# A change to a kernel

A Trainium2 kernel in Tile. Each change is traced through the code before it is run; then its result is given, and at the end why.

## The inputs

From the reference program:

~~~python
D_MODEL = 1024
BATCH = 1
SEQ = 1024
DEPTH = 2
DEC_BATCH = 1
DEC_SEQ = 256
PAST_LEN = 128
HEAD_DIM = 64
A_HEADS = 4
A_VDIM = 2 * HEAD_DIM
B_HEADS = 4
C_HEADS = 4
MEM_TOKENS = 256
GRID_W = 64
NA_ROWS = 8
NA_COLS = 16
T5_BUCKETS = 32
T5_MAX_DIST = 128
Q_BLOCK = 128
D_FF = 2816
CONV_WIDTH = 3
EPS = 1e-6
A_QK = A_HEADS * HEAD_DIM
A_V = A_HEADS * A_VDIM
B_W = B_HEADS * HEAD_DIM
C_W = C_HEADS * HEAD_DIM
MIX_WIDTH = A_V + B_W + C_W
IN_SPLITS = (A_QK, A_QK, A_QK, A_QK, A_V, B_W, B_W, B_W, C_W)
IN_WIDTH = 4 * A_QK + A_V + 3 * B_W + C_W
kernel_name = 'hymba_diff_natten_mem_encoder'
_drawn_inputs = setup_inputs
def setup_inputs(seed: int = 0) -> dict:
    key = jax.random.key(seed)
    ks = jax.random.split(key, 32)
    nrm = jax.random.normal
    f32 = jnp.float32
    def gain(k, shape):
        return 1.0 + 0.02 * nrm(k, shape, f32)
    return {
        'x_prompt': nrm(ks[0], (BATCH, SEQ, D_MODEL), f32),
        'x_sample': nrm(ks[1], (DEC_BATCH, DEC_SEQ, D_MODEL), f32),
        'mem_prompt': nrm(ks[2], (BATCH, MEM_TOKENS, D_MODEL), f32),
        'mem_sample': nrm(ks[3], (DEC_BATCH, MEM_TOKENS, D_MODEL), f32),
        'norm1_g': gain(ks[4], (DEPTH, D_MODEL)),
        'w_in': nrm(ks[5], (DEPTH, D_MODEL, IN_WIDTH), f32) * D_MODEL ** -0.5,
        'qn_a': gain(ks[6], (DEPTH, HEAD_DIM)),
        'kn_a': gain(ks[7], (DEPTH, HEAD_DIM)),
        'lam_q1': 0.1 * nrm(ks[8], (DEPTH, HEAD_DIM), f32),
        'lam_k1': 0.1 * nrm(ks[9], (DEPTH, HEAD_DIM), f32),
        'lam_q2': 0.1 * nrm(ks[10], (DEPTH, HEAD_DIM), f32),
        'lam_k2': 0.1 * nrm(ks[11], (DEPTH, HEAD_DIM), f32),
        'subln_g': gain(ks[12], (DEPTH, A_VDIM)),
        'rel_bias': 0.5 * nrm(ks[13], (T5_BUCKETS, A_HEADS), f32),
        'qn_b': gain(ks[14], (DEPTH, HEAD_DIM)),
        'kn_b': gain(ks[15], (DEPTH, HEAD_DIM)),
        'na_bias': 0.5 * nrm(ks[16], (DEPTH, B_HEADS, 2 * NA_ROWS - 1, 2 * NA_COLS - 1), f32),
        'mem_g': gain(ks[17], (DEPTH, D_MODEL)),
        'w_mem_kv': nrm(ks[18], (DEPTH, D_MODEL, 2 * C_W), f32) * D_MODEL ** -0.5,
        'qn_c': gain(ks[19], (DEPTH, HEAD_DIM)),
        'kn_c': gain(ks[20], (DEPTH, HEAD_DIM)),
        'w_out': nrm(ks[21], (DEPTH, MIX_WIDTH, D_MODEL), f32) * MIX_WIDTH ** -0.5,
        'norm2_g': gain(ks[22], (DEPTH, D_MODEL)),
        'w_up': nrm(ks[23], (DEPTH, D_MODEL, 2 * D_FF), f32) * D_MODEL ** -0.5,
        'conv_w': nrm(ks[24], (DEPTH, CONV_WIDTH, 2 * D_FF), f32) * CONV_WIDTH ** -0.5,
        'conv_b': 0.01 * nrm(ks[25], (DEPTH, 2 * D_FF), f32),
        'w_down': nrm(ks[26], (DEPTH, D_FF, D_MODEL), f32) * D_FF ** -0.5,
    }
def setup_inputs(seed=0):
    import zlib
    import numpy as np
    out = dict(_drawn_inputs(seed))
    spreads = {}
    factors = {'qn_a': 4.185,
     'kn_a': 4.14,
     'lam_q1': 2.99,
     'subln_g': 3.866,
     'qn_b': 8.0,
     'kn_b': 8.0,
     'mem_g': 8.0,
     'qn_c': 8.0,
     'kn_c': 8.0,
     'norm2_g': 3.002,
     'conv_b': 5.872}
    for name, (base, spread) in spreads.items():
        noise = np.random.default_rng([zlib.crc32(name.encode()), seed]).standard_normal(out[name].shape)
        drawn = base * np.exp(spread * noise) if base else spread * noise
        out[name] = __import__('jax').numpy.asarray(drawn.astype(out[name].dtype))
    for name, factor in factors.items():
        out[name] = (out[name] * factor).astype(out[name].dtype)
    return out
~~~

## The kernel

This version passes the check below. Parts that the changes do not touch are left out, as marked.

~~~python
import itertools
import math
from contextlib import ExitStack
import numpy as np
import concourse.bass as bass
import concourse.tile as tile
from concourse import mybir
from concourse._compat import with_exitstack
F32 = mybir.dt.float32
F32R = mybir.dt.float32r
I32 = mybir.dt.int32
AF = mybir.ActivationFunctionType
# ... lines 13 to 18 left out
KD = 8
NFF = 22
# ... lines 21 to 26 left out
G_FF = 28
G_MEM = G_FF + 3 * NFF
NG = G_MEM + 4
V_N1, V_N2, V_NM, V_QK, V_SUB, V_CONV = 0, 16, 32, 48, 60, 62
# ... lines 31 to 33 left out
CH = ((256, 4, 0, 0), (512, 2, 0, 2), (512, 2, 512, 6))
# ... lines 35 to 56 left out
):
# ... lines 58 to 63 left out
    pool = ctx.enter_context(tc.tile_pool(name="slots", bufs=NSLOT))
# ... lines 65 to 67 left out
    pp1 = ctx.enter_context(tc.tile_pool(name="pp1", bufs=4, space=PSUM))
    dram = ctx.enter_context(tc.tile_pool(name="scratch", bufs=1, space=DRAM))
    def slot(shape=(1024,), dt=F32, n="s"):
# ... lines 71 to 78 left out
        return pp1.tile([128, *shape], F32, tag="p1", name=nm(n))
# ... lines 80 to 121 left out
    for l in range(L):
# ... lines 123 to 127 left out
        order += [(l, G_FF), (l, G_FF + 1)]
        for j in range(1, NFF + 1):
            up = [(l, G_FF + 3 * j + i) for i in range(2)] if j < NFF else []
            if j == NFF - 1:
                up.reverse()
            order += up[:1] + [(l, G_FF + 3 * j - 1)] + up[1:]
# ... lines 134 to 151 left out
    def w_ahead(n_split, n_load):
        while ws["sp"] < min(ws["gt"] + n_split, len(order)):
            w_split()
        while ws["ld"] < min(ws["sp"] + n_load, len(order)):
            w_load()
    def w_get(l, g, n_split=1, n_load=2):
        i = ws["gt"]
        assert order[i] == (l, g), (order[i], l, g)
        while ws["sp"] <= i:
            w_split()
        ws["gt"] += 1
        w_ahead(n_split, n_load)
        return hls.pop(i)
# ... lines 165 to 176 left out
    def norm_sq(acc, t, i):
        s = slot(t.shape[1:], n="sq")
        act(out=flat(s), in_=flat(t), func=AF.Square)
        def half(x):
            a = x.shape[1] // 2
            dve.tensor_tensor(out=x[:, 0:a], in0=x[:, 0:a], in1=x[:, a:2 * a], op=OP.add)
            return x[:, 0:a]
        def add():
            x = s
            if t.shape[1] == 4 or i == 3:
                x = half(s)
            if not acc:
                acc.append(x)
            else:
                (pol if now else dve).tensor_tensor(out=acc[0], in0=acc[0], in1=x, op=OP.add)
                if t.shape[1] == 4 or i == 2:
                    acc[0] = half(acc[0])
        now = i == 1 and t.shape[1] == 2
        if now:
            add()
        return (lambda: None) if now else add
    def norm_a(xt):
        acc = []
        for i, t in enumerate(xt):
            norm_sq(acc, t, i)()
        return acc
    def norm_root(acc, T, r=None):
        nt = T // 128
        ps = P1(n="pn")
        x = acc[0][:, 0]
# ... lines 207 to 219 left out
    def norm_parts(xt, st, T, g0, hs, ls, every=4):
        rs = []
        def tile(i):
            def f():
                t = xt[i]
# ... lines 225 to 233 left out
                hs.append(h)
                ls.append(lo)
            return f
        return [lambda: rs.append(norm_spread(st(), T))] + [tile(i) for i in range(len(xt))]
    def norm_stat(acc, T, rs):
        nt = T // 128
        st = norm_root(acc, T, rs)
# ... lines 241 to 248 left out
    def gain_tile(t, i, g0, hs, ls, beside=False):
        a = t.shape[1]
        h, lo = slot(t.shape[1:], F32R, n="hh"), slot(t.shape[1:], F32R, n="hl")
        g = [vcol(g0 + a * i + j) for j in range(a)]
        if beside:
            y = slot(t.shape[1:], n="xg")
            for j in range(a):
                act(out=y[:, j], in_=t[:, j], func=AF.Copy, scale=g[j])
            copy(flat(h), flat(y))
            pol.tensor_tensor(out=flat(lo), in0=flat(y), in1=f32(flat(h)), op=OP.subtract)
        else:
            for j in range(a):
                act(out=h[:, j], in_=t[:, j], func=AF.Copy, scale=g[j])
            for j in range(a):
                dve.scalar_tensor_tensor(out=lo[:, j], in0=t[:, j], scalar=g[j], in1=f32(h[:, j]),
                                         op0=OP.mult, op1=OP.subtract)
        hs.append(h)
        ls.append(lo)
    def gain_split(xt, g0):
        hs, ls = [], []
        for i, t in enumerate(xt):
            gain_tile(t, i, g0, hs, ls)
# ... lines 271 to 325 left out
    def lambdas():
# ... lines 327 to 331 left out
        dve.tensor_reduce(out=e[:, 0:4], in_=pr.rearrange("p a b c -> p (a b) c"), op=OP.add, axis=AX.X)
# ... lines 333 to 377 left out
    def mem_norm(l):
# ... lines 379 to 383 left out
        def sq():
            d["acc"] = norm_a(d["mt"])
        def stat():
            d["spread"] = norm_stat(d["acc"], 512, rsx[:, l, 10:14])
# ... lines 388 to 390 left out
    def mem_products(l, due):
# ... lines 392 to 394 left out
        for i in range(2):
            wh, wl = w_view(w_get(l, G_MEM + i, 2, 2), 8)
# ... lines 397 to 400 left out
            sq.append(qk_square(ps, 512))
        g = [w_view(w_get(l, G_MEM + 2 + i, 2, 2), 4) for i in range(2)]
# ... lines 403 to 434 left out
    def load_x(src, c):
        T, a, _, i0 = CH[c]
        ts = []
        for i in range(KD // a):
            t = slot((a, T), n="x")
            dma(out=flat(t), in_=src[i0 + i])
            ts.append(t)
# ... lines 442 to 445 left out
    def v_units(l, u, g, H, c):
# ... lines 447 to 450 left out
        def unit(tp):
            ps = []
            def f():
                ps.append(P1((2, 256), n="pv"))
                for t in range(2):
                    for k in range(KD):
                        wh, wl = g[k // 4]
                        t1 = 128 * (2 * tp + t)
                        ah, al = fk(H[0], c, k)[:, t1:t1 + 128], fk(H[1], c, k)[:, t1:t1 + 128]
# ... lines 460 to 462 left out
            def e():
                if not vt:
                    vt.append(slot((4, 256), n="vt"))
# ... lines 466 to 473 left out
    def v_get(l, u):
        return [w_view(w_get(l, 2 * u + i, 0 if u != 1 else 1, 1), 4) for i in range(2)]
    def v_begin(l, H):
        g = v_get(l, 2)
        units = v_units(l, 2, g, H, 0)
        units[0][0]()
        early[l] = (g, units)
    def projections(l, H, er, hook):
# ... lines 482 to 484 left out
        def due(at, f):
            later.append((at, next(count), f))
# ... lines 487 to 497 left out
        for c in range(3):
            for i, u in enumerate(us):
                if len(g) == i:
                    g.append(v_get(l, u))
                hook("v", 2 * c + i)
                units = v_units(l, u, g[i], H, c) if c or i or not begun else begun[1]
# ... lines 504 to 517 left out
        for i, (name, p, kind) in enumerate(COLS):
# ... lines 519 to 523 left out
            wh, wl = w_view(w_get(l, G_COL + i, 2 if i == 13 else 1, 2), 8)
            z = slot(n="z")
            grp["z"].append(z)
            for c in (1, 0, 2):
                T, _, t0, _ = CH[c]
                ps = P1(n="pc")
                for k in range(KD):
                    mm3(ps[:, :T], wh[:, k], wl[:, k], fk(H[0], c, k), fk(H[1], c, k), k == 0, k == KD - 1)
# ... lines 532 to 571 left out
        for c in range(3):
            hook("v", 8 + c)
            for k, (f, e) in enumerate(v_units(l, 1, g, H, c)):
# ... lines 575 to 592 left out
    def pipe(steps, filler):
        ticks = {}
        for t, st in enumerate(steps):
            for place, lag, f in st:
                ticks.setdefault(t + lag, []).append((place, t, f))
# ... lines 598 to 609 left out
    def softmax4(st, src, p):
        dve.tensor_reduce(out=st[:, 0:4], in_=src, op=OP.min, axis=AX.X)
        for i in range(4):
            expo(p[:, i], src[:, i], st[:, i:i + 1], st[:, 4 + i:5 + i])
    def panel_step(qk, bias, v_ap, osb):
        d = {}
        def s0():
# ... lines 617 to 628 left out
            dve.tensor_reduce(out=st[:, 0:4], in_=src, op=OP.min, axis=AX.X)
# ... lines 630 to 652 left out
    def c_steps(l, osb, S):
# ... lines 654 to 687 left out
        for p in range(2):
# ... lines 689 to 691 left out
            for qb in range(0, 8, 2):
# ... lines 693 to 695 left out
                st.append(panel_step(qk, None, v_ap(0), lambda p=p, qb=qb: osb[6 + p][0][:, qb:qb + 2, :]))
# ... lines 697 to 699 left out
            st.append(panel_step(qk, None, v_ap(1), lambda p=p: osb[6 + p][1]))
            out.append((prep(p), st))
        return out
    def b_step(i, p, osb, S):
# ... lines 704 to 711 left out
        def s0():
# ... lines 713 to 715 left out
            for hd in range(2):
# ... lines 717 to 728 left out
                d["p"].append(s)
# ... lines 730 to 733 left out
        def s1():
            d["at"] = []
            for hd in range(2):
# ... lines 737 to 746 left out
                d["at"].append(at)
            if nkt == 5:
                for hd in range(2):
                    dve.tensor_copy(d["at"][hd][0:64, 4], p5[0:64, hd])
# ... lines 751 to 762 left out
    def b_steps(l, osb, S):
        def prep(p):
            r = {}
            cp = dve.tensor_copy if p else copy
            def load(hd, i):
                def f():
# ... lines 769 to 778 left out
                    if i == 0:
# ... lines 780 to 784 left out
                        S["bt", p].append((bt, bi))
# ... lines 786 to 788 left out
            def split(hd, i):
                def f():
                    t = r.pop((hd, i))
                    if i == 0:
# ... lines 793 to 795 left out
                        S["bs", p].append(sp)
# ... lines 797 to 803 left out
        for p in range(2):
# ... lines 805 to 812 left out
            out.append((prep(p), st))
        return out
    def a_step(l, h, qb, osb, S):
# ... lines 816 to 818 left out
        def half(c):
            st = d["st"]
            H = S["a", h]
            q, (kh, kl) = H["q"][c], H["k"][c]
# ... lines 823 to 826 left out
            d["p"].append(p)
            m, bl = st[:, c:c + 1], st[:, 2 + c:3 + c]
            ml, mr = st[:, 4 + c:5 + c], st[:, 6 + c:7 + c]
            if hi < 1024:
                dve.tensor_reduce(out=mr, in_=ps[:, hi:], op=OP.min, axis=AX.X)
            if lo:
                dve.tensor_reduce(out=ml, in_=ps[:, :lo], op=OP.min, axis=AX.X)
# ... lines 834 to 872 left out
    def a_sample(l, h, osb, S):
        d = {}
        def s0():
            st = stats()
            H = S["a", h]
            sp, kl, tb = H["sp"], H["skl"], S["tb"][h // 2][:, h % 2]
# ... lines 879 to 916 left out
    def a_prep(l, h, osb, S):
        p, r0 = h // 2, 64 * (h % 2)
        H = S["a", h] = {"q": [None, None], "k": [None, None]}
        r = {}
        cp = copy if h else dve.tensor_copy
        def load_s():
# ... lines 923 to 935 left out
            H["vs"] = vs
        def split_s():
# ... lines 938 to 942 left out
            H.update(sp=sp, skl=kl)
        def load(n):
            def f():
                if n == "q1":
                    H["va"] = slot((8, 128), n="va")
                    dma(out=H["va"], in_=vd[l][p][2:10, :, 128 * (h % 2):128 * (h % 2) + 128].rearrange("t p n -> p t n"))
# ... lines 949 to 951 left out
        def split(n):
            def f():
# ... lines 954 to 956 left out
                H[n[0]][int(n[1]) - 1] = x[0] if n[0] == "q" else x
# ... lines 958 to 995 left out
    def out_pieces(l, stage, MIX, X, src):
# ... lines 997 to 999 left out
        def piece(gi, c, m0, nm_):
            T, a, _, i0 = CH[c]
            def f():
                if gi not in hold:
                    hold[gi] = [x.rearrange("p (m k n) -> p m k n", m=nmc, k=len(ks)) for x in w_get(l, G_OUT + g0 + gi, 1, 1)]
# ... lines 1005 to 1012 left out
                if X[c][m // a] is None:
                    X[c][m // a] = slot((a, T), n="x")
                    dma(out=flat(X[c][m // a]), in_=src[i0 + m // a])
                x = X[c][m // a][:, m % a:m % a + nm_]
# ... lines 1017 to 1024 left out
                if stage < 2 and (m + nm_) % a == 0:
                    xt, i = X[c][m // a], i0 + m // a
                    X[c][m // a] = None
                    stores.append(lambda: dma(out=xd[i], in_=flat(xt)))
# ... lines 1029 to 1031 left out
        for gi in range(n):
            for c in range(3):
                for m0 in range(0, nmc, 2 if c == 0 else 1):
                    pieces.append((gi, c, piece(gi, c, m0, 2 if c == 0 else 1)))
        return pieces
    def ff_up(H, w):
        wh, wl = w_view(w, 8)
        z = {}
        def piece(c, k0, k1):
            def f():
# ... lines 1042 to 1049 left out
                for k in range(k0, k1):
                    mm3(o, wh[:, k], wl[:, k], fk(H[0], c, k), fk(H[1], c, k), k == 0, k == KD - 1)
# ... lines 1052 to 1056 left out
    def ff_conv(l, t, z, a, s):
        w0, w1, w2, b = [vcol(V_CONV + (l * 44 + t) * 4 + i) for i in range(4)]
        out = []
        for acc, c, n in ((a, 1, 1024), (s, 0, 256)):
            def src(c=c):
                return z[0][:, :256] if c == 0 else flat(z[1])
            def f(acc=acc, n=n, src=src):
                act(out=acc, in_=src(), func=AF.Identity, scale=w1, bias=b)
                dve.scalar_tensor_tensor(out=acc[:, 1:n], in0=src()[:, 0:n - 1], scalar=w0, in1=acc[:, 1:n],
                                         op0=OP.mult, op1=OP.add)
            def g(acc=acc, n=n, src=src):
                dve.scalar_tensor_tensor(out=acc[:, 0:n - 1], in0=src()[:, 1:n], scalar=w2, in1=acc[:, 0:n - 1],
# ... lines 1069 to 1071 left out
    def ff_act(av, sv, ag, sg, au, silu=False):
        out = []
        for a, g, n in ((av, ag, 1024), (sv, sg, 256)):
# ... lines 1075 to 1082 left out
            out.append(f)
# ... lines 1084 to 1104 left out
    def ff_down(X, *parts):
        out = []
        for c in range(3):
            T, a, t0, _ = CH[c]
            def step(c, m0, n, T=T, a=a, t0=t0):
                def f():
# ... lines 1111 to 1117 left out
                    x = X[c][m0 // a][:, m0 % a:m0 % a + n]
# ... lines 1119 to 1123 left out
    def layer(l, H, er, hook, tail):
        S = {"tb": [None, None]}
# ... lines 1126 to 1143 left out
        projections(l, H, er, hk)
        mark(nc, f"att{l}")
        MIX = [[[None] * (KD // CH[c][1]) for c in range(3)] for _ in range(2)]
        X = [[None] * (KD // CH[c][1]) for c in range(3)]
# ... lines 1148 to 1150 left out
        for h in range(4):
            steps.append(a_sample(l, h, osb, S))
            steps += [a_step(l, h, qb, osb, S) for qb in range(8)]
        at = {}
        def on(t, f):
            at.setdefault(t, []).append(f)
# ... lines 1157 to 1171 left out
        add(t_a + 3, lambda: [(2600, f) for _, _, f in out_pieces(l, 0, MIX, X, xin if l == 0 else xd)])
# ... lines 1173 to 1186 left out
        add(ta[2] + 6, lambda: [(1300, f) for _, _, f in out_pieces(l, 1, MIX, X, xd)])
        last = {}
        def drop():
# ... lines 1190 to 1194 left out
            last["p"] = out_pieces(l, 2, MIX, X, xd)
# ... lines 1196 to 1219 left out
        def nb(c):
            H2[0][c], H2[1][c] = [], []
            return norm_parts(X[c], lambda: st[c], CH[c][0], V_N2 + 8 * l, H2[0][c], H2[1][c], 4)
        def nr(c):
            st[c] = norm_root(st[c], CH[c][0])
        w_ahead(2, 1)
        for c in (1, 2):
            for i in range(len(X[c])):
                X[c][i] = slot((CH[c][1], CH[c][0]), n="x")
                dma(out=flat(X[c][i]), in_=xd[CH[c][3] + i])
        roots(2, 6, 10)()
        scale((2, 2), (3, 2), eng=None)()
        fin = [f for _, f in done((2, 2), (3, 2))]
        n1, n2, n0 = nb(1), nb(2), nb(0)
        at = {5: fin[:1], 6: fin[1:], 10: [lambda: nr(1)], 13: n1[:2], 14: n1[2:3],
              15: [lambda: w_ahead(2, 1)] + n1[3:4], 17: n1[4:]}
        i = 0
        adds = []
        for c in (1, 2, 0):
            mine = [f for _, cc, f in pcs if cc == c]
            st[c] = []
            per = len(mine) // len(X[c])
            for k, f in enumerate(mine):
                f()
                while adds:
                    adds.pop()()
                if k % per == per - 1:
                    adds.append(norm_sq(st[c], X[c][k // per], k // per))
                for g in at.get(i, ()):
                    g()
                i += 1
        MIX = None
        mark(nc, f"ffn{l}")
        pend = []
        def flush(k=1):
            for _ in range(k):
                if pend:
                    pend.pop(0)()
        au_prev, dn = None, []
        for j in range(NFF):
            t0 = G_FF + 3 * j
            end = j == NFF - 1
            av, sv = slot(n="av"), small()
            if end:
                break
            pv, zv = ff_up(H2, w_get(l, t0, 1, 1))
            if j == 0:
                pg, zg = ff_up(H2, w_get(l, t0 + 1, 1, 1))
                cv = ff_conv(l, j, zv, av, sv)
                for f in pv[:1] + [lambda: nr(2)] + pv[1:2] + adds + pv[2:4] + pg[:1] + n2[:3] + \
                        pg[1:2] + [lambda: nr(0)] + n2[3:4] + pg[2:3] + n2[4:] + pg[3:4]:
                    f()
                for f in pv[4:5] + n0 + pv[5:8] + cv[:2] + pg[4:8] + pv[8:] + cv[2:] + pg[8:]:
                    f()
            else:
                for i, f in enumerate(pv):
                    f()
                    flush(1)
                cv = ff_conv(l, j, zv, av, sv)
                pend += cv
                wd = w_get(l, G_FF + 3 * (j - 1) + 2, 1, 1)
                dn = ff_down(X, (wd, au_prev))
                pg, zg = ff_up(H2, w_get(l, t0 + 1, 1, 1))
                for i, f in enumerate(pg):
                    f()
                    flush(1)
                    for _ in range(2):
                        if dn:
                            dn.pop(0)()
            ag, sg = slot(n="ag"), small()
            au_prev = {}
            pend += ff_conv(l, 22 + j, zg, ag, sg) + ff_act(av, sv, ag, sg, au_prev)
        pg, zg = ff_up(H2, w_get(l, t0 + 1, 1, 1))
        for f in pg[8:] + pg[:8]:
            f()
            flush(1)
        ag, sg = slot(n="ag"), small()
        cv = ff_conv(l, 22 + j, zg, ag, sg)
        pend += cv[2:] + [lambda: act(out=sg, in_=sg, func=AF.Silu)] + cv[:2] + [lambda: act(out=ag, in_=ag, func=AF.Silu)]
        wd = w_get(l, t0 - 1, 1, 1)
        dn = ff_down(X, (wd, au_prev))[:12]
        pv, zv = ff_up(H2, w_get(l, t0, 1, 1))
        au = {}
        cv, ac = ff_conv(l, j, zv, av, sv), ff_act(av, sv, ag, sg, au, True)
        for i, f in enumerate(pv[8:] + pv[:8]):
            f()
            if i == 1:
                pend += cv[2:] + ac[1:]
            flush(1)
# ... lines 1309 to 1315 stand in the diff
        for i, f in enumerate(late[:4]):
            flush(1)
            f()
            tail(X, 0, i)
            if dn:
                dn.pop(0)()
        for f in dn:
            f()
        for i, f in enumerate(late[4:]):
            f()
            tail(X, 1 + i // 8, i % 8)
    with tc.manual_schedule():
        dma(out=vc, in_=vec)
        X = [[]]
        for k in range(2):
            t = slot((4, 256), n="x")
            dma(out=flat(t), in_=xin[k])
            X[0].append(t)
            w_load()
        prologue()
        to_sel = constants()
        w_ahead(0, 4)
        X += [load_x(xin, c) for c in (1, 2)]
        state = {}
        def fresh():
            state["H"] = [[[] for _ in range(3)] for _ in range(2)]
            state["er"], state["spread"] = slot(n="er"), {}
            state["acc"] = [[] for _ in range(3)]
        def stat1(c, l):
            T, _, t0, _ = CH[c]
            b0 = (0, 2, 6)[c]
            state["spread"][c] = norm_stat(state["acc"][c], T, rsx[:, l, b0:b0 + T // 128])
        def rows(c):
            state["spread"].pop(c)(state["er"], ROW[c])
        def tables(what, i, l):
            if what == "v":
                if i == 0:
                    state["mem"] = mem_norm(l)
                if i in (0, 3, 4, 5):
                    state["mem"][(0, 3, 4, 5).index(i)]()
                if i == 3 or i == 5:
                    w_ahead(i // 2, 1)
            if what == "stat":
                stat1(i, l)
            if what == "col" and i == 0:
                na_rows(l)
            if what == "col" and 6 <= i < 10:
                na_load(l, i - 6)
            if what == "col" and 8 <= i < 12:
                na_mask(l, i - 8)
            if what == "col" and i in (1, 2, 3):
                rows(i - 1)
        def hook0(what, i):
            if what == "v" and i < 3:
                c = i
                if c:
                    for k, t in enumerate(X[c]):
                        gain_tile(t, k, V_N1, state["H"][0][c], state["H"][1][c])
                state["acc"][c] = norm_a(X[c])
            if (what, i) == ("col", 3):
                lambdas()
                t5_load()
            if (what, i) == ("col", 5):
                t5_table()
            tables(what, i, 0)
# ... lines 1381 to 1386 stand in the diff
                        dma(out=yout[CH[c][3] + i // 2], in_=flat(X[c][i // 2]))
                    return
                if (c, i) == (0, 0):
# ... lines 1390 to 1400 stand in the diff
                        v_begin(l + 1, state["H"])
            return tail
        def hook1(what, i):
            tables(what, i, 1)
        fresh()
        for l in range(L):
            if l == 0:
                for k, t in enumerate(X[0]):
                    gain_tile(t, k, V_N1, state["H"][0][0], state["H"][1][0])
                    w_split(dve)
                to_sel()
            layer(l, state["H"], state["er"], (hook0, hook1)[l], make_tail(l))
def _layout(inputs):
    a = {k: np.asarray(v) for k, v in inputs.items()}
    f = np.float32
    def feat(xp, xs):
        out = np.empty((10, 128, 1024), f)
        xs = xs.T.reshape(2, 4, 128, 256).transpose(0, 2, 1, 3)
        out[0:2] = xs.reshape(2, 128, 1024)
        for c in range(2):
            xc = xp[512 * c:512 * c + 512].T.reshape(4, 2, 128, 512).transpose(0, 2, 1, 3)
            out[2 + 4 * c:6 + 4 * c] = xc.reshape(4, 128, 1024)
        return out
    xin = feat(a["x_prompt"][0], a["x_sample"][0])
    mem = np.concatenate([a["mem_prompt"][0], a["mem_sample"][0]], 0)
    memin = mem.T.reshape(4, 2, 128, 512).transpose(0, 2, 1, 3).reshape(4, 128, 1024)
    def col(w, c):
        return w[:, c:c + 128].reshape(8, 128, 128).transpose(1, 0, 2).reshape(128, 1024)
    def vunit(w, c):
        return w[:, c:c + 256].reshape(2, 4, 128, 256).transpose(0, 2, 1, 3).reshape(2, 128, 1024)
    gran = np.empty((L, NG, 128, 1024), f)
    for l in range(L):
        wi = a["w_in"][l]
        for u, c in enumerate((1024, 1280, 2048)):
            gran[l, 2 * u:2 * u + 2] = vunit(wi, c)
        base = {"q1": 0, "q2": 256, "k1": 512, "k2": 768, "qb": 1536, "kb": 1792, "qc": 2304}
        for i, (name, p, _) in enumerate(COLS):
            gran[l, G_COL + i] = col(wi, base[name] + 128 * p)
        wo = a["w_out"][l].reshape(8, 128, 8, 128)
        for g0, n, nmc, ks in OUT_ST:
            for g in range(n):
                w = wo[list(ks)][:, :, g * nmc:g * nmc + nmc]
                gran[l, G_OUT + g0 + g] = w.transpose(1, 2, 0, 3).reshape(128, 1024)
        for j in range(NFF):
            gran[l, G_FF + 3 * j] = col(a["w_up"][l], 128 * j)
            gran[l, G_FF + 3 * j + 1] = col(a["w_up"][l], 2816 + 128 * j)
            gran[l, G_FF + 3 * j + 2] = a["w_down"][l][128 * j:128 * j + 128]
        gran[l, G_MEM] = col(a["w_mem_kv"][l], 0)
        gran[l, G_MEM + 1] = col(a["w_mem_kv"][l], 128)
        gran[l, G_MEM + 2:G_MEM + 4] = vunit(a["w_mem_kv"][l], 256)
    vec = np.zeros((128, VEC_W), f)
    for l in range(L):
        vec[:, V_N1 + 8 * l:V_N1 + 8 * l + 8] = a["norm1_g"][l].reshape(8, 128).T
        vec[:, V_N2 + 8 * l:V_N2 + 8 * l + 8] = a["norm2_g"][l].reshape(8, 128).T
        vec[:, V_NM + 8 * l:V_NM + 8 * l + 8] = a["mem_g"][l].reshape(8, 128).T
        for i, n in enumerate(("qn_a", "kn_a", "qn_b", "kn_b", "qn_c", "kn_c")):
            vec[:, V_QK + 6 * l + i] = np.tile(a[n][l], 2)
        vec[:, V_SUB + l] = a["subln_g"][l]
        for t in range(44):
            o = V_CONV + (l * 44 + t) * 4
            vec[:, o:o + 3] = a["conv_w"][l][:, 128 * t:128 * t + 128].T
            vec[:, o + 3] = a["conv_b"][l][128 * t:128 * t + 128]
    lamv = np.stack([a["lam_q1"], a["lam_q2"], a["lam_k1"], a["lam_k2"]])
    cst = np.zeros((128, CST_W), f)
    cst[:, C_ID:C_ID + 128] = np.eye(128)
    cst[:, C_ONE:C_ONE + 128] = 1.0
    cols = np.arange(64)
    lo = np.clip(cols - 8, 0, 48)
    win = (cols[None, :] >= lo[:, None]) & (cols[None, :] < lo[:, None] + 16)
    cst[:, C_MASK:C_MASK + 64] = np.tile(np.where(win, 0.0, BIG), (2, 1))
    for i in range(4):
        for hd in range(2):
            cst[64 * hd:64 * hd + 64, C_SUM + 70 + hd] = 1.0
            for r in (0, 32, 64, 96):
                cst[r + 2 * i + hd, C_BC + 128 * i + 64 * hd:C_BC + 128 * i + 64 * hd + 64] = 1.0
    onehot = np.zeros((32, 512), f)
    for n in range(512):
        rp = n - 255
        m = abs(rp)
        b = m if m < 8 else 7 + sum(m >= t for t in (8, 12, 16, 23, 32, 46, 64, 91))
# ... lines 1481 to 1485 left out
def kernel(**inputs):
# ... lines 1487 to 1493 left out
    for name in _INS:
        x = np.ascontiguousarray(laid[name])
        arrays[f"in_{name}_dram"] = x
        args.append(nc.dram_tensor(f"in_{name}_dram", x.shape, _mybir.dt.from_np(x.dtype), kind="ExternalInput").ap())
    args.append(nc.dram_tensor("out_0_dram", (10, 128, 1024), F32, kind="ExternalOutput").ap())
# ... lines 1499 to 1506 left out
~~~

## The check

Each version is built for the chip and then run in the instruction-level simulator with its race detector on. The run must end, and the outputs must be finite and agree with the reference within bounds. A version can fail by a data race, a semaphore race, a deadlock, NaN or inf, wrong values, a read of memory that it has not written, or a refusal by the build. The simulator fills memory that was never written with NaN and refuses most reads of bytes that still belong to an earlier tile. Tile gives a tile its slot at its first write; tiles of one tag take their slots in the order in which the code first writes them, while other ready work may be reordered; a deadlock over slots is found when the kernel is built. The race detector takes semaphore waits and drains, with what follows from them, as order. Queue order serves between TensorE's matmuls and transposes, except in the row-tile case below; on another engine it does not order a compute instruction's write after an earlier compute instruction's read, whatever the distance. It also counts as data races, when nothing orders them, two engines on one PSUM bank and 32-partition quadrant, reads included; two matmuls from different row tiles of one tiling mode into one bank and quadrant; and two Pool instructions in which different Q7 cores both read or both write the same 16 partitions, the cores being counted from each operand's start partition. A wait on an engine's compute instruction covers its earlier compute instructions. Most reads of SBUF or PSUM bytes last written under another tensor's name are refused, padding included.

## Change 1, to the kernel above

~~~diff
--- before.py
+++ after.py
@@ -1309,7 +1309,7 @@
             if i > 1 and len(dn) > 6:
                 dn.pop(0)()
         pend += ff_end(l, j, zv, av, ag, au)
-        wd2 = w_get(l, G_FF + 3 * (NFF - 1) + 2, 4, 1)
+        wd2 = w_get(l, G_FF + 3 * (NFF - 1) + 2, 0, 1)
         late = ff_down(X, (wd2, au))[:12] + ff_down(X, (wd, au_prev), (wd2, au))[12:]
         while len(pend) > 4:
             flush(1)
@@ -1381,6 +1381,9 @@
         def make_tail(l):
             last = l == L - 1
             late = []
+            def begin(c, k):
+                gain_tile(X[c][k], k, V_N1 + 8 * (l + 1), state["H"][0][c], state["H"][1][c], c > 0)
+                late.append(norm_sq(state["acc"][c], X[c][k], k))
             def tail(X, c, i):
                 if last:
                     if i % 2 == 1:
@@ -1390,11 +1393,12 @@
                     fresh()
                 while late:
                     late.pop(0)()
+                if c == 1 and i in (1, 3, 5):
+                    w_ahead((i + 1) // 2 + i // 5, 1)
                 if i % 2 == 1:
                     k = i // 2
                     dma(out=xd[CH[c][3] + k], in_=flat(X[c][k]))
-                    gain_tile(X[c][k], k, V_N1 + 8 * (l + 1), state["H"][0][c], state["H"][1][c], c > 0)
-                    late.append(norm_sq(state["acc"][c], X[c][k], k))
+                    begin(c, k)
                     if (c, i) == (2, 7):
                         late.pop()()
                     if (c, i) == (1, 7):
~~~

### Trace

1. Hunks in order.
 - `wd2 = w_get(..., 0, 1)` was `(..., 4, 1)`. It touches weight granules, the slots pool and the counters `ws["sp"]`, `ws["ld"]`, `ws["gt"]`.
 - New `begin(c, k)` in `make_tail` holds the old `gain_tile` and `norm_sq` lines. It touches the x tiles, the H tiles and the accumulators.
 - `tail` gains `w_ahead((i + 1) // 2 + i // 5, 1)` at c=1, i=1, 3, 5, and calls `begin(c, k)`.

2. Weight counters. Let gt be N after `wd2`. Before the change, `w_ahead(4, 1)` pushed sp to N+4 and ld to N+5. Now `w_ahead(0, 1)` leaves sp as it is and takes ld to sp+1. In the tail, i=1 gives 1+0=1, i=3 gives 2+0=2 and i=5 gives 3+1=4. So sp goes to N+1, N+2, N+4, and ld ends at N+5.

3. Could a consumer come before its split? The consumer in the tail is `v_begin(l + 1, ...)`, which takes two granules. The diff places the (1,7) test after i=5, and `w_get` also runs `while ws["sp"] <= i: w_split()`. The `assert order[i] == (l, g)` depends on gt, which the change leaves alone. At i=5 two splits may run with one granule loaded. The old call asked for up to four splits in a row by the same loop. The body of `w_split` is left out, but the request is no larger. Splits made later hold fewer slots early on and the same number by (1,5). In the last layer `if last:` comes first, and `wd2` is the last entry of `order`. The weight move closes.

4. Names in `begin`. Its parameters are `c, k`. Its body reads `X[c][k]`, `l`, `state` and `late`. `late` and `l` belong to `make_tail`, and `state` to the kernel body. Which X is it? `tail(X, c, i)` has X as a parameter, but `begin` is a sibling of `tail` and does not see it. `make_tail(l)` binds no X, so the name resolves to the kernel body's list: `X = [[]]`, filled from `xin[k]`, then `X += [load_x(xin, c) for c in (1, 2)]`.

5. Could that list have become layer 0's result? `layer` makes its own list, `X = [[None] * ... for c in range(3)]`, and calls `tail(X, 0, i)` with it. No printed line writes that list back to the outer one, and `out_pieces` and the xd reloads put new slots in the local list only. The outer list therefore still names the ten tiles read from `xin`: two of shape (4,256) and eight of (2,512).

6. First trip in layer 0, (0,1): k=0. The dma stores the local `X[0][0]` to xd correctly. `begin(0, 0)` then scales the outer `X[0][0]`, which is layer 0's input. A middle trip, (1,3), takes outer `X[1][1]`, and the last, (2,7), outer `X[2][3]`. Shapes and indices fit, so Python raises nothing. Layer 1's H and its norm sums would come from the network's input instead of layer 0's output, while the residual stream in xd is right. If the kernel ran, the values would be wrong.

7. Does it get as far as running? In the earlier version the last readers of those ten tiles were `gain_tile` and `norm_a(X[c])` in the start code and `hook0`, at layer 0's v stage. Their slots could return then. A tile's release depends on all of its accessors, so these tiles now stay live until layer 0's tail, through attention and the whole feed-forward.

8. Pressure in 4 KiB slots (`shape=(1024,)`, fp32). At the last up product (j=21) the live tiles are H2 hi 10 and lo 10, the local X 10 and the stale X 10, which makes 40. Still needed are the `wd` hi/lo pair (2), the up pair (2), `au_prev` (2), `ag` and `av`. That is about 48. The `wd2` pair must be written before `late` starts, with granules loaded ahead, which gives 51 or more. The Trainium skill's SBUF page gives about 208 KiB usable per partition, 52 such slots if nothing else existed. Constants, `vc` (414 columns or more), `small()` tiles and stats also take room. NSLOT is left out, so the exact margin cannot be formed.

9. What is the wait? A new slot in the feed-forward needs a stale x tile released. That release needs the `gain_tile` read in the tail, which on its engines stands behind feed-forward work needing the new slot. That is a cycle over slots, found at build. Attention, with 20 MIX tiles and its panels, may close the same cycle sooner.

10. Weighing. The wrong `X` in `begin` is certain. Its first consequence should be the slot cycle, because ten of some fifty slots stay pinned through layer 0. If NSLOT left ten spare, the result would be finite wrong values from layer 1. The weight-split move looks sound. Forecast: deadlock over slots, with wrong values as the alternative.

Verdict before the run: it deadlocks (chance of passing: 2 in 100).

### Result

The version deadlocked.

~~~text
DeadlockException: Deadlock detected!
Tile pq418_3122 (needed by I-3123, InstMatmult from kernel.py::313) is waiting for a slot of tag 'p1' of pool 'pp1' (bufs=4); all of that tag's slots are held by pq416_3108, pq417_3111, pv399_2958, pv414_3056.
Tile hr398_2955 (needed by I-2956, InstDMACopy from kernel.py::582) is waiting for a slot of tag 's' of pool 'slots' (bufs=48); all of that tag's slots are held by bt395_2948, bt396_2949, er16_179, hh40_301, hh42_307, hh44_313, hh46_319, hh54_391, hh56_397, hh58_403, hh60_409, hl41_302, hl43_308, hl45_314, hl47_320, hl55_392, hl57_398, hl59_404, hl61_410, hr394_2943, hr397_2952, qo378_2849, vb392_2939, wh368_2805, wh370_2809, wh389_2934, wl369_2806, wl371_2810, wl390_2935, wr373_2815, x10_167, x11_169, x12_171, x13_173, x14_175, x15_177, x1_140, x3_144, x8_163, x9_165, z280_2166, z300_2306, z3 [cut]
If the tiles on a line above must be live at the same time, raise bufs= for their tag or give some of them another tag.
  line 1503, in kernel: with _tile.TileContext(nc) as tc:
~~~

## Trying a fix

Steps 4 to 9 found it: `begin(c, k)` closes over the outer `X`. All ten input tiles, x1_140 to x15_177, stand among the holders of the 48 slots of tag `s` while hr398_2955 waits; the list is cut. `begin` must receive `tail`'s `X`.

~~~diff
--- before.py
+++ after.py
@@ -1382,5 +1382,5 @@
             last = l == L - 1
             late = []
-            def begin(c, k):
+            def begin(X, c, k):
                 gain_tile(X[c][k], k, V_N1 + 8 * (l + 1), state["H"][0][c], state["H"][1][c], c > 0)
                 late.append(norm_sq(state["acc"][c], X[c][k], k))
@@ -1399,5 +1399,5 @@
                     k = i // 2
                     dma(out=xd[CH[c][3] + k], in_=flat(X[c][k]))
-                    begin(c, k)
+                    begin(X, c, k)
                     if (c, i) == (2, 7):
                         late.pop()()
~~~

With `X` passed in, `begin` scales and squares layer 0's result, so the ten input tiles have no reader left in the tail and return their slots early, as before the change. The remaining risk is the moved weight splits: they reach the same total of four by (1, 5), before the next layer's first units are due, but allocate among the new H tiles. The 48 slots should suffice, since fewer weights are held earlier. Chance of passing: 88 in 100.

The patched version passed the check.

The run confirms the cause and the patch together: with `X` passed in, the build found no deadlock and the check passed, though the patched version was not run on a chip. The patch cures the fault for the check. It gives up neither the helper nor the moved weight splits, and adds no order beyond the tail's own reads. The run tested the split move only together with `begin`, so it does not prove that move alone.

## Why change 1 failed

The rule that decides is that a slot returns only after every accessor of its tile. It is Tile's rule; which tiles are read comes from Python's name resolution. Before the change these lines stood inside `tail`, whose parameter `X` hid the outer list. The input tiles therefore had their last printed readers in the `gain_tile` calls and `norm_a` at the start.

On a chip. The build stops while the instructions are being ordered, so no program exists and nothing reaches a chip.

The trace in hindsight. The forecast was right. Step 4 decided it, and step 7 drew the consequence.

Step 8 left the margin open because NSLOT is left out; the message gives 48 slots, and the step's count of 51 exceeds that. Step 9 described the cycle in the feed-forward and left open that attention "may close the same cycle sooner". The blocked `hr` load, beside `bt` holders, points to the attention preparation, and the `hh`, `hl`, `z`, `qo` and `pv` holders suggest that the projections were not yet finished.

The wrong values of step 6 were not run. They come from the same lines, and the patched version does not have them. That version keeps the `w_ahead` move, so step 3's closing stands in the simulator, as part of the whole change.

To carry over. When lines move into a helper defined beside a function rather than inside it, resolve every name that had been that function's parameter. If an outer variable of the same name exists, check both the data read and how long the new late read keeps the outer tiles' slots.
